# A change to a kernel

A Trainium2 kernel in Tile. Each change is traced through the code before it is run; then its result is given, and at the end why.

## The inputs

From the reference program:

~~~python
D_MODEL = 1024
BATCH = 1
SEQ = 1024
DEPTH = 1
HEAD_DIM = 64
A_GROUPS = 12
A_WIDTH = A_GROUPS * HEAD_DIM
A_CHUNK = 128
B_BLOCKS = 12
B_WIDTH = 768
B_BLOCK_DIM = B_WIDTH // B_BLOCKS
B_CONV = 4
RG_C = 8.0
C_HEADS = 12
C_WIDTH = C_HEADS * HEAD_DIM
C_CONFIGS = ((128, 1), (512, 4), (2048, 16))
ATT_BLOCK = 128
N_BUCKETS = 32
MAX_DISTANCE = 2048
N_BRANCH = 3
D_FF = 2816
FFN_CONV = 3
EPS = 1e-6
NEG_INF = -1e30
IN_COLS = 2 * A_WIDTH + 2 * B_WIDTH + 3 * C_WIDTH + N_BRANCH * D_MODEL
kernel_name = "hybrid_gated_parallel_mixers"
_first_inputs = setup_inputs
~~~

The reference program's inputs, by name, type and shape:

~~~text
x: float32 [1, 1024, 1024]
c: float32 [1, 1024]
w_ada: float32 [1, 1024, 6144]
b_ada: float32 [1, 6144]
norm1: float32 [1, 1024]
w_in: float32 [1, 1024, 8448]
a_ln: float32 [1, 768]
a_ws: float32 [1, 12, 128, 128]
a_bs: float32 [1, 12, 128]
b_conv_w: float32 [1, 4, 768]
b_conv_b: float32 [1, 768]
b_wa: float32 [1, 12, 64, 64]
b_ba: float32 [1, 768]
b_wx: float32 [1, 12, 64, 64]
b_bx: float32 [1, 768]
b_lam: float32 [1, 768]
rel_table: float32 [32, 12]
p_a: float32 [1, 768, 1024]
p_b: float32 [1, 768, 1024]
p_c: float32 [1, 768, 1024]
w_out: float32 [1, 1024, 1024]
norm2: float32 [1, 1024]
f_wgate: float32 [1, 1024, 2816]
f_wup: float32 [1, 1024, 2816]
f_conv_w: float32 [1, 3, 2816]
f_conv_b: float32 [1, 2816]
f_wdown: float32 [1, 2816, 1024]
final_norm: float32 [1024]
~~~

## The kernel

This version passes the check below. Parts that the changes do not touch are left out, as marked.

~~~python
import math
from collections import deque
from contextlib import ExitStack
import numpy as np
import concourse.bass as bass
import concourse.tile as tile
from concourse import mybir
from concourse._compat import with_exitstack
from concourse.masks import make_identity
F32 = mybir.dt.float32
F32R = mybir.dt.float32r
BF16 = mybir.dt.bfloat16
# ... lines 13 to 16 left out
P = 128
S = 1024
D = 1024
KD = D // P
NT = S // P
HALF = 512
W = 768
KW = W // P
NH = 12
HD = 64
# ... lines 27 to 57 left out
def trunk(ctx: ExitStack, tc: tile.TileContext, I: dict, out: bass.AP, dbg=None):
# ... lines 59 to 63 left out
        I[n] = I[n][0]
    x = I["x"]
    const = ctx.enter_context(tc.tile_pool(name="const", bufs=1))
    dram = ctx.enter_context(tc.tile_pool(name="dram", bufs=1, space=DRAM))
    ring = ctx.enter_context(tc.tile_pool(name="ring", bufs=1))
# ... lines 69 to 75 left out
    v_scr = dram.tile([S, W], F32, name="v_scr")
    av_scr = dram.tile([S, W], F32, name="av_scr")
    def rows_scr(name, n):
        return [dram.tile([P, S], F32, name=f"{name}{k}_scr") for k in range(n)]
    z_scr = {n: rows_scr(n, KW) for n in ("au", "bx", "bg")}
    qk_scr = {n: [dram.tile([2, HD, S], F32, name=f"{n}{h}_scr") for h in range(NH)]
              for n in "qk"}
# ... lines 83 to 102 left out
        raw = ring.tile([P] + shape, F32, tag="raw", bufs=4, name="raw")
# ... lines 104 to 112 left out
    def weight_combos(a11, a12, a21, a22, shape, engs=(pool, dve, pool, dve), l_engs=(dve, pool)):
        src = {"A11": a11, "A12": a12, "A22": a22}
        formed = {"S1": (a21, OP.add, a22), "S2": ("S1", OP.subtract, a11), "S3": (a11, OP.subtract, a21),
                  "S4": (a12, OP.subtract, "S2")}
# ... lines 117 to 126 left out
    ORDER = (("A11", "B11", "x"), ("A12", "B21", "y"), ("S1", "T1", "z"), ("S2", "T2", "x"), ("S3", "T3", "x"),
             ("A22", "T4", "w"), ("S4", "B22", "z"))
    def unit_evac(wn, banks, m0, m1):
        if wn == "A11":
            act.activation(m0[0], banks["x"], AF.Copy)
        elif wn == "A12":
            dve.tensor_tensor(m0[0], banks["y"], m0[0], op=OP.add)
        elif wn == "S2":
            act.activation(m0[1], banks["x"], AF.Copy)
        elif wn == "S3":
            act.activation(m1[0], banks["x"], AF.Copy)
            dve.tensor_tensor(m1[1], banks["z"], m1[0], op=OP.add)
        elif wn == "A22":
            dve.tensor_tensor(m1[0], m1[0], banks["w"], op=OP.subtract)
        elif wn == "S4":
            dve.tensor_tensor(m0[1], banks["z"], m0[1], op=OP.add)
    def unit_raw(v0, v1):
        return raw_tile(v0, [KD, P]), raw_tile(v1, [KD, P])
    def unit_ws(gb, tcomb, raws, m0, m1):
# ... lines 146 to 148 left out
        for wn, tn, bk in ORDER:
            wh, wl = get(wn)
# ... lines 151 to 160 left out
            unit_evac(wn, banks, m0, m1)
            yield
    def unit_plain(gb, tco, raws, m0, m1, order):
# ... lines 164 to 168 left out
        for i, h, hk in order:
# ... lines 170 to 180 left out
            if not fresh:
                dst = (m0, m1)[i][h]
                if i:
                    dve.tensor_copy(dst, banks[i, h])
                else:
                    act.activation(dst, banks[i, h], AF.Copy)
            yield
    def run(unit):
        for _ in unit:
            pass
    LA, LB, LOAD = 5, 4, 12
    class Unit:
# ... lines 193 to 196 left out
        def part(self, rel, name, blocks, shape):
            it = {"rel": rel}
            formed = {"S1": ("A21", OP.add, "A22"), "S2": ("S1", OP.subtract, "A11"), "S3": ("A11", OP.subtract, "A21"),
                      "S4": ("A12", OP.subtract, "S2")}
            def first():
                bl = blocks()
                if name in formed:
                    x_, op, y_ = formed[name]
                    bl[name] = ring_tmp(shape)
                    dve.tensor_tensor(bl[name], bl[x_], bl[y_], op=op)
                it["h"] = ring.tile([P] + shape, F32R, tag="wh", bufs=8, name="wh")
                act.activation(it["h"], bl[name], AF.Copy)
            def second():
                it["l"] = ring.tile([P] + shape, F32R, tag="wl", bufs=8, name="wl")
                dve.tensor_tensor(it["l"], blocks()[name], it["h"].bitcast(F32), op=OP.subtract)
            it["first"], it["second"] = first, second
            self.items.append(it)
            return it
    FIXED = [ORDER[i] for i in (0, 1, 2, 3, 6, 4, 5)]
    def evac_fixed(wn, banks, m0, m1):
        if wn == "S1":
            act.activation(m1[1], banks["z"], AF.Copy)
        elif wn == "S3":
            act.activation(m1[0], banks["x"], AF.Copy)
            dve.tensor_tensor(m1[1], banks["x"], m1[1], op=OP.add)
        else:
            unit_evac(wn, banks, m0, m1)
    def stream_ws(gb, tcomb, views, ot, post):
        u = Unit(views, [KD, P])
        bl, banks, out_ = {}, {}, []
        def blocks():
            if not bl:
                (r0, r1) = u.raws
                bl.update(A11=r0[:, :4, :], A12=r0[:, 4:, :], A21=r1[:, :4, :], A22=r1[:, 4:, :])
            return bl
        for i, (wn, tn, bk) in enumerate(FIXED):
            it = u.part(i, wn, blocks, [4, P])
            def mm(wn=wn, tn=tn, bk=bk, it=it):
                fresh = bk not in banks
                if fresh:
                    banks[bk] = gb(bk)
                j = 0
                for k in range(4):
                    th, tl = tcomb[tn][k]
                    for a, b in ((it["h"], th), (it["h"], tl), (it["l"], th)):
                        pe.matmul(banks[bk], a[:, k, :], b, start=(fresh and j == 0), stop=(j == 11),
                                  skip_group_check=True)
                        j += 1
            def evac(wn=wn):
                if not out_:
                    out_.extend(ot())
                m0, m1 = out_
                evac_fixed(wn, banks, (m0[:, 0], m0[:, 1]), (m1[:, 0], m1[:, 1]))
                return post(0, m0) if wn == "S4" else post(1, m1) if wn == "A22" else []
            u.slots.append((mm, evac))
        return u
    def stream_ts(gb, tcomb, views, ot, post):
        u = Unit(views, [4, 256])
        bls, banks, outs = [{}, {}], [{}, {}], [None, None]
        def blocks(p):
            if not bls[p]:
                bls[p].update(zip(("A11", "A12", "A21", "A22"), [r[:, 2 * p:2 * p + 2, :] for r in u.raws]))
            return bls[p]
        for i, (wn, tn, bk) in enumerate(FIXED):
            its = [u.part(2 * i + p, wn, lambda p=p: blocks(p), [2, 256]) for p in range(2)]
            for t2 in range(2):
                def mm(tn=tn, bk=bk, its=its, t2=t2):
                    fresh = bk not in banks[t2]
                    if fresh:
                        banks[t2][bk] = gb()
                    for i in range(2):
                        t = 2 * t2 + i
                        sl = slice(t * P, t * P + P)
                        j = 0
                        for k in range(4):
                            th, tl = tcomb[tn][k]
                            wh, wl = its[k // 2]["h"], its[k // 2]["l"]
                            for a, b in ((th, wh), (th, wl), (tl, wh)):
                                pe.matmul(banks[t2][bk][:, 256 * i:256 * i + 256], a[:, sl], b[:, k % 2, :],
                                          start=(fresh and i == 0 and j == 0), stop=(j == 11), skip_group_check=True)
                                j += 1
                def evac(wn=wn, t2=t2):
                    if outs[t2] is None:
# ... lines 280 to 286 stand in the diff
    def feed(*queues):
        for q in queues or (side, rest):
            while q:
                if next(q[0], StopIteration) is not StopIteration:
                    break
                q.popleft()
    class Stream:
        def __init__(self):
            self.todo, self.n, self.later, self.at = [], 0, {}, 0
        def add(self, u):
            for it in u.items:
                it["pos"] = self.n + it["rel"]
            self.todo += [(max(0, self.n - LOAD), 0, u.load)]
            self.todo += [(max(0, it["pos"] - LB), 1, it["second"]) for it in u.items]
            self.todo += [(max(0, it["pos"] - LA), 0 if it["pos"] < LA else 2, it["first"]) for it in u.items]
            self.todo += [(self.n + i, 3, mm) for i, (mm, _) in enumerate(u.slots)]
            self.todo += [(self.n + i, 5, evac) for i, (_, evac) in enumerate(u.slots)]
            self.n += len(u.slots)
        def call(self, marks=()):
            todo = self.todo + [(s_, -1, f) for s_, f in marks]
            todo += [(s_, 4, None) for s_ in range(self.n)]
            for s_, kind, f in sorted(todo, key=lambda x_: x_[:2]):
                if kind == 4:
                    feed()
                    for g in self.later.pop(s_, ()):
                        g()
                elif kind == 5:
                    for d, g in f():
                        self.later.setdefault(s_ + d, []).append(g)
                else:
                    f()
            while side or rest:
                feed()
            for s_ in sorted(self.later):
                for g in self.later[s_]:
                    g()
    def run_fed(unit):
        for _ in unit:
            feed()
    ps1 = ctx.enter_context(ExitStack())
    pp = ps1.enter_context(tc.tile_pool(name="ps1", bufs=1, space=PSUM))
    ppm = ps1.enter_context(tc.tile_pool(name="ps1m", bufs=1, space=PSUM, side="right"))
    def gb1(bk=None):
        return pp.tile([P, HALF], F32, tag="g", bufs=6, name="g")
    def mb1():
        return ppm.tile([P, HALF], F32, tag="m", bufs=2, name="m")
    x1 = ctx.enter_context(ExitStack())
    xc = {n: x1.enter_context(tc.tile_pool(name=f"xc1{n}", bufs=1, side="right"))
          for n in ("B11", "B21", "T1", "B22", "T4", "T3")}
# ... lines 336 to 343 stand in the diff
    init = st.enter_context(tc.tile_pool(name="init", bufs=1))
    crow = init.tile([8, P], F32, name="crow")
    nc.scalar.dma_start(crow, I["c"].rearrange("o (k p) -> (o k) p", p=P))
    xh_s = ctx.enter_context(ExitStack())
    xh = xh_s.enter_context(tc.tile_pool(name="xh", bufs=1, side="right"))
    early = {}
    def load_early(q):
        for k in range(0, KD, 2):
            for third, tag in ((1, "T3"), (0, "B22")):
                w = xc[tag].tile([P, 2, 256], F32, tag=tag, bufs=8, name="adaw")
                nc.sync.dma_start(w, kview(I["w_ada"], third * D + q * 256, 256, k * P, (k + 2) * P))
                early[third, q, k], early[third, q, k + 1] = w[:, 0], w[:, 1]
    def load_early_half():
        for third, tag in ((1, "T3"), (0, "B22")):
            for k in range(KD):
                w = xslot(xc, tag, F32, "adaw")
                nc.sync.dma_start(w, I["w_ada"][k * P:(k + 1) * P, third * D + HALF:(third + 1) * D])
                early[third, "h", k] = w
    xts = []
    for t in range(NT):
        xt = (init if t < 4 else xh).tile([P, D], F32, tag="xt", bufs=4, name="xt")
        nc.sync.dma_start(xt, x[t * P:(t + 1) * P, :])
        xts.append(xt)
    load_early(0)
    load_early(1)
    first = [unit_raw(kview(I["w_in"], COL["bx"] + j * P, P), kview(I["w_in"], COL["bx"] + (j + 1) * P, P))
             for j in (0, 2)]
    load_early_half()
    at = {}
    def row_block(parts, name):
        rows = init.tile([P, P], F32, tag="rows", bufs=1, name=name)
        pool.memset(rows, 0.0)
        r0 = 0
        for n_, ap in parts:
            nc.gpsimd.dma_start(rows[r0:r0 + ap.shape[0]], ap)
            at[n_] = r0
            r0 += ap.shape[0]
        return rows
    def vec(n_):
        return I[n_].rearrange("(k p) -> k p", p=P)
    def taps(n_):
        return I[n_].rearrange("j (k p) -> (j k) p", p=P)
    rows0 = row_block([("b_ada", vec("b_ada")), ("norm1", vec("norm1")), ("norm2", vec("norm2")),
                       ("b_conv_w", taps("b_conv_w")), ("b_conv_b", vec("b_conv_b")), ("b_ba", vec("b_ba")),
                       ("b_bx", vec("b_bx")), ("b_lam", vec("b_lam"))], "rows0")
    act.activation(crow, crow, AF.Silu)
    pt = mb1()
    pe.transpose(pt[:, :8], crow, ident[:8, :8])
    cond = const.tile([P, 8], F32, name="cond")
    dve.tensor_copy(cond, pt[:, :8])
    cpad = init.tile([P, 40], F32, name="cpad")
    dve.memset(cpad, 0.0)
    dve.tensor_copy(cpad[:, :8], cond)
    heads = init.tile([P, 1], F32, name="heads")
    dve.memset(heads, 0.0)
    for g in range(0, P, 32):
        dve.memset(heads[g:g + 1], 1.0)
    cols = []
    def to_cols(rows):
        pt = mb1()
        pe.transpose(pt[:, :P], rows, ident)
        col = const.tile([P, P], F32, name=f"cols{len(cols)}")
        dve.tensor_copy(col, pt[:, :P])
        cols.append(col)
    to_cols(rows0)
    def c0(n_, j=0, n=1):
        return cols[0][:, at[n_] + j:at[n_] + j + n]
    def c1(n_, j=0, n=1):
        return cols[1][:, at[n_] + j:at[n_] + j + n]
    def ada_part(pl, third, q):
        acc = pl.tile([P, 256], F32, tag="adaa", bufs=2, name="adaa")
        col = third * D + 256 * q
        for kh in range(2):
            wt = raw_tile(kview(I["w_ada"], col, 256, 512 * kh, 512 * kh + 512), [4, 256])
            for i in range(4):
                k = 4 * kh + i
                if k == 0:
# ... lines 421 to 424 left out
    def ada_cols(pl, dst, third, q):
# ... lines 426 to 429 left out
        dve.tensor_tensor(dst[:, 2 * q:2 * q + 2], pt[:, 0:2], c0("b_ada", 8 * third + 2 * q, 2), op=OP.add)
# ... lines 431 to 440 left out
    def block(tco, pl, name, kk, src, l_eng=pool, h_eng=None, pair=False):
# ... lines 442 to 448 left out
    def early_quarter(q):
# ... lines 450 to 458 left out
        for j in range(4):
            pe.matmul(pt[:, j:j + 1], acc[:, j * P:(j + 1) * P], heads, start=True, stop=True)
# ... lines 461 to 475 left out
    def modulate(eng, dst, src, k):
        if eng is act:
            act.activation(dst, src, AF.Identity, scale=mod1[:, 0, k:k + 1], bias=mod1[:, 1, k:k + 1])
        else:
            eng.tensor_scalar(dst, src, mod1[:, 0, k:k + 1], mod1[:, 1, k:k + 1], op0=OP.mult, op1=OP.add)
    xr = {}
    for k in range(0, KD, 2):
        pair = xc["T4"].tile([P, 2, HALF], F32, tag="T4", bufs=4, name="xr")
        xr[k, 0], xr[k + 1, 0] = pair[:, 0], pair[:, 1]
    for h in range(2):
        for i in range(4):
            t = 4 * h + i
            rs = rms(xts[t], init, init.tile([P, D], BF16, tag="t4", bufs=1, name="junk"))
            dve.tensor_scalar(xts[t], xts[t], rs, None, op0=OP.mult)
        for k in range(KD):
            pt = gb1()
            for i in range(4):
                pe.transpose(pt[:, i * P:(i + 1) * P], xts[4 * h + i][:, k * P:(k + 1) * P], ident)
            if h and k % 2 == 0:
                pair = init.tile([P, 2, HALF], F32, tag="xt", bufs=4, name="xr1")
                xr[k, 1], xr[k + 1, 1] = pair[:, 0], pair[:, 1]
            if k % 4:
                act.activation(xr[k, h], pt, AF.Copy)
            else:
                dve.tensor_copy(xr[k, h], pt)
        if h == 0:
            early_quarter(0)
    xh_s.close()
    xc["T2"] = x1.enter_context(tc.tile_pool(name="xc1T2", bufs=1, side="right"))
    for q in range(2):
        if q:
            early_quarter(q)
        for h in range(2):
            for k in (2 * q, 2 * q + 1):
                modulate(dve, xr[k, h], xr[k, h], k)
                if h:
                    hl = xslot(xc, "T2"), xslot(xc, "T2")
                    split_to(*hl, xr[k, 1], (dve, pool)[k % 2])
                    tcomb["B12"][k] = hl
                else:
                    block(tcomb, xc, "B11", k, xr[k, 0], (dve, pool)[k % 2])
    early_half()
    rows1 = row_block([("f_conv_w", taps("f_conv_w")), ("f_conv_b", vec("f_conv_b")), ("a_bs", I["a_bs"])], "rows1")
    to_cols(rows1)
    ms_ = [ot2(), ot2()]
    late_ = [(0, 0, 1), (1, 0, 1), (0, 1, 1)]
    orders = ([(0, 0, 0), (0, 1, 0), (1, 0, 0), (1, 1, 0)] + late_ + [(1, 1, 1)],
              [(0, 0, 0), (0, 1, 0), (1, 0, 0)] + late_ + [(1, 1, 0), (1, 1, 1)])
    last_bank = lambda i, h: mb1() if (i, h) == (1, 0) else gb1()
    units = [unit_plain(gb_, tcomb, r, [m0[:, h] for h in range(2)], [m1[:, h] for h in range(2)], o_)
             for r, (m0, m1), gb_, o_ in zip(first, ms_, (lambda i, h: gb1(), last_bank), orders)]
    def go(*js):
        for j in js:
            next(units[j])
    go(0, 0, 0, 0, 1, 1, 1)
    b11, b12 = [[xr[k, h] for k in range(4)] for h in range(2)]
    b21, b22 = [[xr[k, h] for k in range(4, KD)] for h in range(2)]
    for h, half in enumerate((b21, b22)):
        for kk in range(4):
            modulate((act if kk % 2 else dve) if h else dve, half[kk], half[kk], kk + 4)
            block(tcomb, xc, ("B21", "B22")[h], kk, half[kk], (pool, dve)[kk % 2])
        go(0, 0, 1, 1)
    run(units[1])
    for kk in range(4):
        t1 = xslot(xc, "T2", F32, "t1")
        dve.tensor_tensor(t1, b12[kk], b11[kk], op=OP.subtract)
        block(tcomb, xc, "T1", kk, t1, (dve, pool)[kk % 2])
    for kk in range(4):
        dve.tensor_tensor(b12[kk], b22[kk], b12[kk], op=OP.subtract)
        t2 = xslot(xc, "T3", F32, "t2")
        dve.tensor_tensor(t2, b12[kk], b11[kk], op=OP.add)
        block(tcomb, xc, "T2", kk, t2, (pool, dve)[kk % 2])
        t4 = init.tile([P, HALF], F32, tag="t4", bufs=1, name="t4") if kk == 3 else b21[kk]
        dve.tensor_tensor(t4, t2, b21[kk], op=OP.subtract)
        b21[kk] = t4
    for kk in range(4):
        block(tcomb, xc, "T3", kk, b12[kk], (pool, dve)[kk % 2])
    for kk in range(4):
        block(tcomb, xc, "T4", kk, b21[kk], (pool, dve)[kk % 2], pair=True)
    st.close()
    for j, mm in enumerate(ms_):
        for i, m in enumerate(mm):
            nc.scalar.dma_start(z_scr["bx"][2 * j + i], m.rearrange("p a b -> p (a b)"))
    def pair_views(col, j):
        return kview(I["w_in"], col + j * P, P), kview(I["w_in"], col + (j + 1) * P, P)
# ... lines 561 to 585 stand in the diff
            yield
        onehot = pl.tile([NB, 2, RW], F32, name="onehot")
        nc.gpsimd.dma_start(onehot, I["k_onehot"])
        rel = pl.tile([NB, NH], F32, name="rel")
        nc.gpsimd.dma_start(rel, I["rel_table"])
        relx = pl.tile([NB, NH, NB], F32, name="relx")
        addts = [pl.tile([P, RW], F32, tag="addt", bufs=2, name="addt") for _ in range(2)]
        for cfg, addt in enumerate(addts):
            nc.gpsimd.dma_start(addt, I["k_add"][:, cfg, :])
        for _ in range(3):
            yield
        dve.tensor_scalar(relx, rel[:, :, None].to_broadcast([NB, NH, NB]), -1.0, None, op0=OP.mult)
        for cfg in range(2):
            addt = addts[cfg]
            for g in range(3):
                pt = mb1()
                pe.matmul(pt[:, :RW], relx[:, 4 * g:4 * g + 4, :].rearrange("b h i -> b (h i)"), onehot[:, cfg, :],
                          start=True, stop=True)
                t = pl.tile([P, RW], F32, tag="btab", bufs=2, name="btab")
                yield
                dve.tensor_tensor(t, pt[:, :RW], addt, op=OP.add)
                nc.scalar.dma_start(b_scr[cfg * NH + 4 * g:cfg * NH + 4 * g + 4, :]
                                    .rearrange("h (i u) -> (h i) u", u=RW), t)
    def recurrence_consts(rg, res):
        lam = c0("b_lam", 0, KW)
        sp = rg.tile([P, KW], F32, name="sp")
        zz = rg.tile([P, KW], F32, name="zz")
        w_ = rg.tile([P, KW], F32, name="w_")
        w2 = rg.tile([P, KW], F32, name="w2")
        dve.tensor_scalar(zz, lam, -1.0, None, op0=OP.mult)
        dve.tensor_scalar(sp, zz, 0.0, None, op0=OP.max)
        dve.tensor_tensor(zz, zz, lam, op=OP.min)
        act.activation(zz, zz, AF.Exp)
        dve.tensor_scalar(w2, zz, 2.0, None, op0=OP.add)
        dve.reciprocal(w2, w2)
        dve.tensor_tensor(w_, zz, w2, op=OP.mult)
        dve.tensor_tensor(w2, w_, w_, op=OP.mult)
        dve.tensor_scalar(zz, w2, 2.0 / 19, 2.0 / 17, op0=OP.mult, op1=OP.add)
        yield
        for j in range(15, 0, -2):
            if j == 7:
                yield
            dve.tensor_tensor(zz, zz, w2, op=OP.mult)
            dve.tensor_scalar(zz, zz, 2.0 / j, None, op0=OP.add)
        dve.tensor_tensor(zz, zz, w_, op=OP.mult)
        dve.tensor_tensor(sp, sp, zz, op=OP.add)
        spp = rg.tile([P, KW], F32, name="spp")
        spn = rg.tile([P, KW], F32, name="spn")
        dve.tensor_scalar(spp, sp, 8.0, None, op0=OP.mult)
        dve.tensor_scalar(spn, sp, -8.0, None, op0=OP.mult)
        res += [spp, spn]
        yield
    def recurrence(rg, ct, res):
        def rt(tag, name):
            return rg.tile([P, S + 3], F32, tag=tag, bufs=1, name=name)
        rows = slice(ct * P, ct * P + P)
        xp = rt("xp", "xp")
        pool.memset(xp[:, :3], 0.0)
        nc.gpsimd.dma_start(xp[:, 3:], z_scr["bx"][ct])
        bd = rg.tile([P, 2, P], F32, tag="bd", bufs=1, name="bd")
        pool.memset(bd, 0.0)
        for g, wn in enumerate(("b_wa", "b_wx")):
            for b in range(2):
                nc.gpsimd.dma_start(bd[64 * b:64 * b + 64, g, 64 * b:64 * b + 64], I[wn][2 * ct + b])
        yield
        yield
        spp, spn = res
        xv = rt("xv", "xv")[:, :S]
        act.activation(xv, xp[:, 3:], AF.Identity, scale=c0("b_conv_w", 3 * KW + ct), bias=c0("b_conv_b", ct))
        yield
        for j in range(3):
            dve.scalar_tensor_tensor(xv, xp[:, j:j + S], c0("b_conv_w", j * KW + ct), xv, op0=OP.mult, op1=OP.add)
            yield
        rr = rt("rr", "rr")[:, :S]
        ii = rt("ii", "ii")[:, :S]
        for g, (dst, bn) in enumerate(((rr, "b_ba"), (ii, "b_bx"))):
            for h in range(2):
                pt = mb1()
                pe.matmul(pt, bd[:, g, :], xv[:, HALF * h:HALF * h + HALF], start=True, stop=True)
                act.activation(dst[:, HALF * h:HALF * h + HALF], pt, AF.Sigmoid, bias=c0(bn, ct))
            yield
        aa = rt("xp", "aa")[:, :S]
        th = rt("th", "th")[:, :S]
# ... lines 669 to 676 left out
        gg = rt("rr", "gg")[:, :S]
# ... lines 678 to 683 left out
        hs = rt("ii", "hs")[:, :S]
# ... lines 685 to 688 left out
    def spatial_gating(sg):
# ... lines 690 to 698 left out
        for _ in range(3):
# ... lines 700 to 717 left out
        def fetch_ct(ct, early):
# ... lines 719 to 727 left out
            else:
                uu = sg.tile([P, S], F32, tag="uu", bufs=1, name="uu")
# ... lines 730 to 733 left out
        for _ in range(3):
            yield
        for ct in range(KW):
# ... lines 737 to 752 left out
            for i in range(2):
                pt = mb1()
                pe.matmul(pt, wst[:, i, :], vs[:, :, HD * i:HD * i + HD], start=True, stop=True)
                act.activation(vs[:, :, HD * i:HD * i + HD], pt.rearrange("p (n c) -> p n c", c=HD), AF.Identity,
# ... lines 757 to 778 left out
    m0, m1 = ot2()
    run(unit_ws(gb1, tcomb, unit_raw(*pair_views(COL["bx"], 4)), (m0[:, 0], m0[:, 1]), (m1[:, 0], m1[:, 1])))
    for i, m in enumerate((m0, m1)):
        nc.scalar.dma_start(z_scr["bx"][4 + i], m.rearrange("p a b -> p (a b)"))
    def store_heads(name, c, j, t):
        for i in range(2):
            nc.scalar.dma_start(qk_scr[name][2 * j + i][c], t[HD * i:HD * i + HD, :])
    def split_heads(name, j, m, hlp):
        mf = m.rearrange("p a b -> p (a b)")
        h, l = [hlp().tile([P, S], F32R, tag="hl", bufs=3, name="hl") for _ in range(2)]
# ... lines 789 to 803 left out
    def project_heads(name, j, hlp):
        def post(i, m):
            return [(1, lambda: side.append(split_heads(name, j + i, m, hlp)))]
        return stream_ws(gb1, tcomb, pair_views(COL["c" + name], j), ot2, post)
    def late(ad):
# ... lines 809 to 818 left out
        for _ in range(3):
# ... lines 820 to 822 left out
            w = raws.pop(i)
            if k == 0:
                acc = ad.tile([P, HALF], F32, tag="adaa", bufs=1, name="adaa")
                dve.tensor_scalar(acc, w, cond[:, k:k + 1], None, op0=OP.mult)
            else:
                dve.scalar_tensor_tensor(acc, w, cond[:, k:k + 1], acc, op0=OP.mult, op1=OP.add)
            if k:
                yield
            if k < KD - 1:
                continue
            if a == 2:
                row = ad.tile([1, HALF], F32, tag="grow", bufs=1, name="grow")
                c = a * D + HALF * h
                nc.gpsimd.dma_start(row, I["b_ada"][c:c + HALF].rearrange("(o n) -> o n", o=1))
                yield
                pt = mb1()
                for q in range(2):
                    pe.matmul(pt[0:1, 256 * q:256 * q + 256], ones[:, 0:1], acc[:, 256 * q:256 * q + 256], start=(q == 0),
                              stop=(q == 1), skip_group_check=True)
                yield
                dve.tensor_tensor(row, row, pt[0:1, :], op=OP.add)
                nc.gpsimd.dma_start(g_rows[a][:, HALF * h:HALF * h + HALF], row)
            else:
                pt = mb1()
                for j in range(4):
                    pe.matmul(pt[:, j:j + 1], acc[:, j * P:(j + 1) * P], ones[:, 0:1], start=True, stop=True)
                yield
                dve.tensor_tensor(mod2[:, 4 - a, 4 * h:4 * h + 4], pt[:, 0:4], c0("b_ada", 8 * a + 4 * h, 4), op=OP.add)
        for q in range(2):
            scale_cols(mod2, "norm2", q)
    sched = ctx.enter_context(ExitStack())
    sched.enter_context(tc.manual_schedule(engines={mybir.EngineType[e] for e in "PE,Activation,DVE,Pool,SP".split(",")}))
    stream = Stream()
    marks = []
    pools = ExitStack()
    side_pool = {}
    def mark(f):
        marks.append((stream.n, f))
    def phase(open_, queues):
        def enter():
            while side or rest:
                feed()
            pools.close()
            for n in open_:
                side_pool[n] = pools.enter_context(tc.tile_pool(name=n, bufs=1))
            queues()
        mark(enter)
    def gate_units(*js):
        for j in js:
            stream.add(project(COL["z"], g_scr, AF.Sigmoid, j))
    def queue_recurrence():
        res = []
        side.append(recurrence_consts(side_pool["rg"], res))
        side.extend(recurrence(side_pool["rg"], ct, res) for ct in range(KW))
    phase(["bt"], lambda: side.append(bias_tables(side_pool["bt"])))
    for j in (0, 2):
        stream.add(project(COL["bg"], z_scr["bg"], AF.Gelu_apprx_tanh, j))
    phase(["rg"], queue_recurrence)
    stream.add(project(COL["bg"], z_scr["bg"], AF.Gelu_apprx_tanh, 4))
    for j in range(3):
        stream.add(project_rows(j))
        gate_units(2 * j)
    for j in range(0, KW, 2):
        stream.add(project(COL["au"], z_scr["au"], AF.Gelu_apprx_tanh, j))
    phase(["sg"], lambda: side.append(spatial_gating(side_pool["sg"])))
    gate_units(6, 8, 10, 12, 14, 16)
    phase(["hl", "ad"], lambda: rest.append(late(side_pool["ad"])))
    for name in "qk":
        for j in range(0, KW, 2):
            stream.add(project_heads(name, j, lambda: side_pool["hl"]))
    gate_units(18, 20)
    heads = {}
    def queue_heads():
        hd_s.enter_context(pools.pop_all())
        heads["hd"] = side_pool["hd"]
        heads[0] = load_head(0)
    hd_s = ctx.enter_context(ExitStack())
# ... lines 900 to 913 stand in the diff
            for q in range(4):
                if cfg == 0:
                    src = bass.AP(tensor=row.tensor, offset=row.offset + 127 - q, ap=[[RW - 4, 32], [1, 256]])
                else:
                    src = bass.AP(tensor=row.tensor, offset=row.offset + 127 - 32 * q, ap=[[RW - 1, 32], [1, 256]])
                nc.sync.dma_start(bt[32 * q:32 * q + 32, cfg, :], src)
        return qp, kh, kl, bt
    def turn_queries(qp):
        qd = heads["hd"].tile([P, S], F32R, tag="qd", bufs=1, name="qd")
        for j in range(0, S, HALF):
            act.activation(qd[:, j:j + HALF].rearrange("p (r c i) -> p r c i", r=4, c=4),
                           qp[:, j:j + HALF].bitcast(F32).rearrange("p (c r i) -> p r c i", r=4, c=4), AF.Copy)
        return qd
    phase(["hd"], queue_heads)
    gate_units(22)
    stream.call(marks)
    heads["qd"] = turn_queries(heads[0][0])
    head0 = heads[0]
    sched.close()
    x1.close()
    ps1.close()
    ps2 = ctx.enter_context(ExitStack())
    pq = {n: ps2.enter_context(tc.tile_pool(name=f"ps2{n}", bufs=1, space=PSUM)) for n in "gt"}
    ps2a = ctx.enter_context(ExitStack())
    pqa = {n: ps2a.enter_context(tc.tile_pool(name=f"ps2{n}", bufs=1, space=PSUM, side="right")) for n in "so"}
    def gbank(name="g"):
        return pq["g"].tile([P, HALF], F32, tag="g", bufs=2, name=name)
    def tbank(name="t"):
        return pq["t"].tile([P, HALF], F32, tag="t", bufs=2, name=name)
    def sbank(name="s"):
        return pqa["s"].tile([P, HALF], F32, tag="s", bufs=2, name=name)
    def obank(name="o"):
        return pqa["o"].tile([P, HALF], F32, tag="o", bufs=2, name=name)
    mp_s = ctx.enter_context(ExitStack())
    mrg = [mp_s.enter_context(tc.tile_pool(name=f"mrg{h}", bufs=1, side="right")) for h in range(2)]
    mp = mp_s.enter_context(tc.tile_pool(name="mp", bufs=1, side="right"))
    merged = [mp.tile([P, S], F32, tag="m", bufs=8, name="m") for _ in range(KD)]
    def oT(h):
        return mrg[h].tile([P, HALF], F32R, tag="oT", bufs=2 * KW, name="oT")
    def load_branch(b, h, ks):
        res = {}
        for k in ks:
            hh, ll = oT(h), oT(h)
            raw = ll.bitcast(F32)
            nc.sync.dma_start(raw, o_scr[b][k][:, HALF * h:HALF * h + HALF])
            split_to(hh, ll, raw, dve if b == "a" or k % 2 == 0 else pool)
            res[k, h] = (hh, ll)
        return res
    MORDER = [(0, 0), (1, 0), (0, 1), (1, 1)] + [(c, h) for c in range(2, 6) for h in range(2)] \
        + [(6, 0), (7, 0), (6, 1), (7, 1)]
    def merge(b, zi, emit, xs, then=None, k0=0, k1=KW, chunk=6):
        n = k1 - k0
        g = 3 if n > 4 else 2
        loaded = {}
        def load(co):
            gate = raw_tile(g_scr[zi * KD + co], [S])
            raw = raw_tile(kview(I["p_" + b], co * P, P, k0 * P, k1 * P), [n, P])
            ws = [ring_split(raw[:, p:min(p + g, n), :], [min(g, n - p), P], (dve, pool)[(p // g) % 2])
                  for p in range(0, n, g)]
            loaded[co] = (gate, ws)
        order = [(0, 0), (0, 1), (1, 0), (1, 1)] * (b == "a") + MORDER[4 * (b == "a"):]
        for at_, (co, h) in enumerate(order):
            for nxt, _ in order[at_:at_ + 2]:
                if nxt not in loaded:
                    load(nxt)
            gate, ws = loaded[co]
            sl = slice(HALF * h, HALF * h + HALF)
            pt = gbank("gp")
            j = 0
            for k in range(n):
                wh, wl = ws[k // g]
                xh, xl = xs[k0 + k, h]
                for a_, b_ in ((wh, xh), (wh, xl), (wl, xh)):
                    pe.matmul(pt, a_[:, k % g, :], b_, start=(j == 0), stop=(j == 3 * n - 1))
                    j += 1
                    if j == 3 * n:
                        emit(co, h, sl, pt, gate[:, sl])
# ... lines 991 to 999 left out
    def load_values(ap, hp, stat):
# ... lines 1001 to 1004 left out
        v23 = [ap.tile([P, 4, P], F32, tag="v23", bufs=3, name="v23") for _ in range(2)]
# ... lines 1006 to 1011 left out
    def head_steps(ap, h, pairs):
        hp, hh = divmod(h, 2)
        rows = slice(HD * hh, HD * hh + HD)
        st_ = {}
        pms = [None] * len(SLOTS)
        def load():
            st_["in"] = load_head(h) if h else head0
            if h == 0:
                st_["qd"] = heads["qd"]
# ... lines 1021 to 1025 left out
        def logits(s_):
            qp, kh, kl, bt = st_["in"]
# ... lines 1028 to 1032 left out
            for cfg, idx, nb in SLOTS[s_]:
                n = P * nb
                if cfg == 0:
                    lq = qp[:, P * idx:P * idx + P]
# ... lines 1037 to 1041 left out
                for kt in (kh, kl):
                    pe.matmul(sb[:, of:of + n], lq, kt[:, ks], start=(of == 0 and kt is kh), stop=(kt is kl),
                              skip_group_check=True)
                todo.append((cfg, idx, of, n))
# ... lines 1046 to 1090 left out
        def outputs(s_):
# ... lines 1092 to 1097 left out
            for cfg, idx, nb in SLOTS[s_]:
                j, r = divmod(idx, 4)
                for b in range(nb):
                    todo[j].append((cfg, idx, r, nb, b, i))
                    i += 1
            n = max(len(t) for t in todo)
            for m in range(n):
                for j in range(2):
# ... lines 1106 to 1109 left out
                    o_ = ob[HD * j:HD * j + HD]
# ... lines 1111 to 1117 left out
        def finish():
# ... lines 1119 to 1121 left out
            if hp < CSPLIT:
                os_ = ring_tmp([HALF])
                act.activation(tok(os_), ob, AF.Copy)
                for j in range(2):
                    nc.scalar.dma_start(o_scr["c"][hp][rows, HALF * j:HALF * j + HALF], os_[HD * j:HD * j + HD])
            else:
                for j in range(2):
# ... lines 1129 to 1131 left out
                    src = ob[HD * j:HD * j + HD]
# ... lines 1133 to 1155 left out
    with tc.tile_pool(name="att", bufs=1) as ap, tc.manual_schedule(engines={mybir.EngineType.PE}):
# ... lines 1157 to 1162 left out
        for _, _, f in sorted(steps, key=lambda x_: x_[:2]):
            f()
        for _ in fill:
# ... lines 1166 to 1171 left out
    mhl = [[(xslot(xc2m, mtag[k // 2], name="mh"), xslot(xc2m, mtag[k // 2], name="ml")) for _ in range(2)]
           for k in range(KD)]
    pc = []
    for q in range(4):
        raw = raw_tile(kview(I["p_c"], 256 * q, 256, CSPLIT * P, W), [KW - CSPLIT, 256])
        pc.append(ring_split(raw, [KW - CSPLIT, 256], (dve, pool)[q % 2]))
# ... lines 1178 to 1201 left out
    with ExitStack() as gl_s:
# ... lines 1203 to 1210 left out
        for h in range(2):
            x2 = [x2p[h].tile([P, D], F32, tag="x2", bufs=4, name="x2") for _ in range(4)]
            for i in range(4):
                nc.scalar.dma_start(x2[i], x[(4 * h + i) * P:(4 * h + i + 1) * P, :])
            for c in range(2):
                cs = slice(HALF * c, HALF * c + HALF)
                pts = [pwo.tile([P, HALF], F32, tag="wo", bufs=4, name="go") for _ in range(4)]
# ... lines 1218 to 1235 left out
            def mod_t(k, dst):
# ... lines 1237 to 1239 left out
                if k % 2:
                    act.activation(dst, pt, AF.Identity, scale=mod2[:, 0, k:k + 1], bias=mod2[:, 1, k:k + 1])
                else:
                    dve.tensor_scalar(dst, pt, mod2[:, 0, k:k + 1], mod2[:, 1, k:k + 1], op0=OP.mult, op1=OP.add)
# ... lines 1244 to 1248 left out
            else:
                xhi = [x2p[0].tile([P, 2, HALF], F32, tag="x2", bufs=4, name="xhi") for _ in range(4)]
                b12, b22 = [[t[:, i] for t in xhi] for i in range(2)]
                t1, t2 = [[xslot(xc2, "T3", F32, n) for _ in range(4)] for n in ("t1", "t2")]
# ... lines 1253 to 1261 left out
        for kk in range(4):
            sub(t1[kk], b12[kk], xlow[kk])
            block(tcomb2, xc2, "T1", kk, t1[kk], (dve, pool)[kk % 2])
            sub(t2[kk], b22[kk], t1[kk])
            sub(b12[kk], b22[kk], b12[kk])
        for kk in range(4):
            block(tcomb2, xc2, "T2", kk, t2[kk], (dve, pool)[kk % 2])
            sub(t2[kk], t2[kk], xlow[kk + 4])
        for kk in range(4):
            block(tcomb2, xc2, "T3", kk, b12[kk], (dve, pool)[kk % 2])
        for kk in range(4):
            block(tcomb2, xc2, "T4", kk, t2[kk], (dve, pool)[kk % 2])
# ... lines 1274 to 1279 left out
    def gate_row(pl):
# ... lines 1281 to 1287 left out
        for i in range(2 * KD):
            h, k = divmod(i, KD)
            fetch(i + 1)
            for _ in range(4):
# ... lines 1292 to 1298 left out
            for _ in range(3):
# ... lines 1300 to 1313 left out
    def conv(k, gp, ys):
        for i in range(2):
            f, y, g = k + KH * i, ys[i], gp[i]
            act.activation(y, g[:, 2:], AF.Identity, scale=c1("f_conv_w", 2 * KF + f), bias=c1("f_conv_b", f))
            for j in range(2):
                dve.scalar_tensor_tensor(y, g[:, j:j + S], c1("f_conv_w", j * KF + f), y, op0=OP.mult, op1=OP.add)
# ... lines 1320 to 1340 left out
    STEPS = (("x", "B11", "A11"), ("y", "B21", "A12"), ("z", "ta", "S1"), ("x", "tb", "S2"), ("z", "B22", "S4"),
             ("x", "tc", "S3"), ("x", "td", "A22"))
# ... lines 1343 to 1349 left out
    def down_load(tn, wn, k, raw=None):
        raw = ring.tile([P, 2, HALF], F32, tag="raw", bufs=4, name="raw") if raw is None else raw
        nc.sync.dma_start(raw[:, 0], token_rows(tn, k))
        if wn != "S3":
            nc.sync.dma_start(raw[:, 1], block_rows({"S1": "A21", "S2": "A11", "S4": "A12"}.get(wn, wn), k))
        return raw
    begun = []
    with (tc.tile_pool(name="ffg", bufs=1) as ffg, tc.tile_pool(name="ffy", bufs=1) as ffy,
          tc.tile_pool(name="ffu", bufs=1) as ffu, tc.tile_pool(name="ff", bufs=1) as ff):
        rest.append(gate_row(ff))
        for k in range(KH):
            gp = [ffg.tile([P, S + 2], F32, tag="gp", bufs=3, name="gp") for _ in range(2)]
            for g in gp:
                pool.memset(g[:, :2], 0.0)
            up = [ffu.tile([P, 2, HALF], F32, tag="up", bufs=3, name="up") for _ in range(2)]
            raws = [unit_raw(kview(w, k * P, P), kview(w, (KH + k) * P, P)) for w in (I["f_wgate"], I["f_wup"])]
            dst = [[(g[:, 2:2 + HALF], g[:, 2 + HALF:]) for g in gp], [(u[:, 0], u[:, 1]) for u in up]]
            if k == 0:
                order = [(i, h, hk) for h in range(2) for i in range(2) for hk in range(2)]
                gate, upper = [unit_plain(lambda i, h, bk=bk: gb3(bk if h else "x"), tcomb2, r, *d, order)
                               for bk, r, d in zip("zw", raws, dst)]
                for unit in (gate, upper):
                    for _ in range(4):
                        next(unit)
            else:
                gate, upper = [unit_ws(gb3, tcomb2, r, *d) for r, d in zip(raws, dst)]
# ... lines 1376 to 1378 left out
            ys = [ffy.tile([P, S], F32, tag="y", bufs=2, name="y") for _ in range(2)]
            side.append(conv(k, gp, ys))
# ... lines 1381 to 1385 left out
            side.append(down_tokens(k, up, ys))
# ... lines 1387 to 1389 left out
    dn = ctx.enter_context(tc.tile_pool(name="dn", bufs=1))
    sums = ctx.enter_context(tc.tile_pool(name="sums", bufs=1))
    lp = ctx.enter_context(tc.tile_pool(name="last", bufs=1))
    held, held3 = [[sums.tile([P, HALF], F32, tag=n, bufs=KH, name=n) for _ in range(KH)] for n in ("held", "held3")]
# ... lines 1394 to 1402 left out
    res = [dn.tile([P, D], F32, tag="res", bufs=NT, name="res") for _ in range(NT)]
    ms = [dn.tile([P, 2], F32, tag="ms2", bufs=NT, name="ms") for _ in range(NT)]
# ... lines 1405 to 1410 left out
    def at_slot(s_, kind, f):
        todo.append((max(0, s_), kind, f))
    def settle(d, t, sl):
        dve.tensor_tensor(d, d, g2b[:, sl], op=OP.mult)
        dve.tensor_tensor(res[t][:, sl], res[t][:, sl], d, op=OP.add)
    def square(t, dh):
        junk = dn.tile([P, HALF], BF16, tag="junk", bufs=2, name="junk")
        act.activation(junk, res[t][:, (lo, hi)[dh]], AF.Square, scale=1.0 / math.sqrt(D),
# ... lines 1419 to 1424 left out
    def finish(t):
        for dsl in (lo, hi):
            dve.scalar_tensor_tensor(res[t][:, dsl], res[t][:, dsl], ms[t][:, 0:1], fnb[:, dsl], op0=OP.mult,
                                     op1=OP.mult)
    def store(t):
        for dsl in (lo, hi):
            nc.sync.dma_start(out[0, t * P:(t + 1) * P, dsl], res[t][:, dsl])
    def row(si, k, need, slot, alone=False):
        _, tn, wn = STEPS[si]
        it = {}
        def load():
            if si == 0 and k < len(begun):
                it["raw"] = begun[k]
            elif alone:
                it["raw"] = down_load(tn, wn, k, lp.tile([P, 2, HALF], F32, tag="lraw", bufs=2, name="lraw"))
            else:
                it["raw"] = down_load(tn, wn, k)
            if wn == "S1":
                nc.sync.dma_start(held[k], block_rows("A22", k))
# ... lines 1444 to 1446 left out
        def high():
            raw = it["raw"]
            w = raw[:, 1]
            if wn == "S3":
                w = held3[k]
            elif wn in ("S1", "S2", "S4"):
                w = held[k]
                x_, op, y_ = {"S1": (raw[:, 1], OP.add, w), "S2": (w, OP.subtract, raw[:, 1]),
                              "S4": (raw[:, 1], OP.subtract, w)}[wn]
                dve.tensor_tensor(w, x_, y_, op=op)
            it["src"] = raw[:, 0], w
            it["h"] = [tile_("wh") for _ in range(2)]
            for h, src in zip(it["h"], it["src"]):
                act.activation(h, src, AF.Copy)
        def low():
            it["l"] = [tile_("wl") for _ in range(2)]
            for l, h, src in zip(it["l"], it["h"], it["src"]):
# ... lines 1464 to 1467 left out
        return lambda: [(h, l) for h, l in zip(it["h"], it["l"])]
    banks, cs = {}, {}
    def part(name):
        return [dn.tile([P, HALF], F32, tag="part", bufs=8, name=name) for _ in range(4)]
# ... lines 1472 to 1485 left out
    for si in range(7):
# ... lines 1487 to 1501 left out
        if si in settled:
            c, t0, dh = settled[si]
            for tp in range(4):
# ... lines 1505 to 1507 left out
                if dh:
                    at_slot(slot + 3 + tp, 4, lambda t=t: finish(t))
                    at_slot(slot + 4 + tp, 4, lambda t=t: store(t))
# ... lines 1511 to 1523 left out
    def last_settle(tp):
        d = dn.tile([P, HALF], F32, tag="part", bufs=8, name="c01")
        dve.tensor_tensor(d, banks["x"][tp], g2b[:, hi], op=OP.mult)
        dve.tensor_tensor(res[tp][:, hi], res[tp][:, hi], d, op=OP.add)
        square(tp, 1)
        finish(tp)
        store(tp)
# ... lines 1531 to 1535 left out
    for t in range(NT):
        at_slot(20 + 2 * t, 0, lambda t=t: nc.sync.dma_start(res[t], x2_scr[t]))
    for _, _, f in sorted(todo, key=lambda x_: x_[:2]):
# ... lines 1539 to 1543 left out
def kernel(**inputs):
# ... lines 1545 to 1553 left out
    out = nc.dram_tensor("out_0_dram", (1, S, D), F32, kind="ExternalOutput").ap()
# ... lines 1555 to 1558 left out
~~~

## The check

Each version is built for the chip and then run in the instruction-level simulator with its race detector on. The run must end, and the outputs must be finite and agree with the reference within bounds. A version can fail by a data race, a semaphore race, a deadlock, NaN or inf, wrong values, a read of memory that it has not written, or a refusal by the build. The simulator fills memory that was never written with NaN and refuses most reads of bytes that still belong to an earlier tile. Tile gives a tile its slot at its first write; tiles of one tag take their slots in the order in which the code first writes them, while other ready work may be reordered; a deadlock over slots is found when the kernel is built.

## Change 1, to the kernel above

~~~diff
--- before.py
+++ after.py
@@ -280,7 +280,7 @@
                         outs[t2] = ot()
                     m0, m1 = outs[t2]
                     evac_fixed(wn, banks[t2], (m0[:, 0], m0[:, 1]), (m1[:, 0], m1[:, 1]))
-                    return post(t2, m0, m1) if wn == "A22" else []
+                    return post(t2, 0, m0) if wn == "S4" else post(t2, 1, m1) if wn == "A22" else []
                 u.slots.append((mm, evac))
         return u
     side, rest = deque(), deque()
@@ -336,8 +336,7 @@
     wk_s = ctx.enter_context(ExitStack())
     wk = wk_s.enter_context(tc.tile_pool(name="wk", bufs=1))
     def ot2():
-        t = wk.tile([P, 2, 2, HALF], F32, tag="ot", bufs=2, name="ot")
-        return t[:, 0], t[:, 1]
+        return [wk.tile([P, 2, HALF], F32, tag="ot", bufs=4, name="ot") for _ in range(2)]
     def xslot(pl, tag, dt=F32R, name="xs"):
         return (pl[tag] if isinstance(pl, dict) else pl).tile([P, HALF], dt, tag=tag, bufs=8, name=name)
     st = ctx.enter_context(ExitStack())
@@ -561,25 +560,24 @@
     def project(col, dst, f, j):
         def post(i, m):
             flat = m.rearrange("p a b -> p (a b)")
-            return [(1, lambda: act.activation(flat, flat, f)), (2, lambda: nc.scalar.dma_start(dst[j + i], flat))]
+            d = 1 if i else 3
+            return [(d, lambda: act.activation(flat, flat, f)), (d + 1, lambda: nc.scalar.dma_start(dst[j + i], flat))]
         return stream_ws(gb1, tcomb, pair_views(col, j), ot2, post)
     def project_rows(j):
         cc = [512 * j, 512 * j + 256]
         dsts = [(v_scr, COL["cv"], c, None) if c < W else (av_scr, COL["av"], c - W, AF.Gelu_apprx_tanh) for c in cc]
         views = [kview(I["w_in"], col + c, 256, 512 * kh, 512 * kh + 512)
                  for (_, col, c, _) in dsts for kh in range(2)]
-        def post(t2, m0, m1):
+        def post(t2, i, m):
             def store(m, dst, c):
                 for h in range(2):
                     r0 = h * HALF + 2 * t2 * P
                     nc.scalar.dma_start(dst[r0:r0 + 2 * P, c:c + 256].rearrange("(a p) c -> p a c", p=P),
                                         m[:, h].rearrange("p (a c) -> p a c", a=2))
-            res = []
-            for m, (dst, _, c, f) in zip((m0, m1), dsts):
-                if f:
-                    res.append((1, lambda m=m, f=f: act.activation(m, m, f)))
-                res.append((2 if f else 1, lambda m=m, dst=dst, c=c: store(m, dst, c)))
-            return res
+            dst, _, c, f = dsts[i]
+            if f:
+                return [(1, lambda: act.activation(m, m, f)), (2, lambda: store(m, dst, c))]
+            return [(1, lambda: store(m, dst, c))]
         return stream_ts(gb1, tcomb, views, ot2, post)
     def bias_tables(pl):
         for _ in range(2):
@@ -900,14 +898,14 @@
     def load_head(h):
         if h % 2 == 0:
             qp = heads["hd"].tile([P, S], F32R, tag="qp", bufs=1, name="qp")
-            kk = heads["hd"].tile([P, 2, S], F32R, tag="qk", bufs=1, name="qk")
+            kk = [heads["hd"].tile([P, S], F32R, tag="qk", bufs=2, name="qk") for _ in range(2)]
         else:
-            qp, kk = [wk.tile([P, 2, S], F32R, tag="ot", bufs=2, name="qk") for _ in range(2)]
-            qp = qp[:, 0]
+            qp, *kk = [wk.tile([P, S], F32R, tag="ot", bufs=4, name="qk") for _ in range(3)]
         nc.gpsimd.dma_start(qp, qk_scr["q"][h].rearrange("c b s -> (c b) s"))
-        for i in range(2):
-            nc.gpsimd.dma_start(kk[HD * i:HD * i + HD], qk_scr["k"][h].rearrange("c b s -> b c s"))
-        kh, kl = kk[:, 0], kk[:, 1]
+        for c in range(2):
+            for i in range(2):
+                nc.gpsimd.dma_start(kk[c][HD * i:HD * i + HD], qk_scr["k"][h][c])
+        kh, kl = kk
         bt = heads["hd"].tile([P, 2, 256], F32, tag="bt", bufs=2, name="bt")
         for cfg in range(2):
             row = b_scr[cfg * NH + h:cfg * NH + h + 1, :]
~~~

### Trace

1. The hunks, in order.
 - `stream_ts` evac: `post(t2, m0, m1)` at A22 becomes `post(t2, 0, m0)` at S4 and `post(t2, 1, m1)` at A22.
 - `ot2`: one `[P, 2, 2, HALF]` tile with bufs=2 becomes two `[P, 2, HALF]` tiles, tag "ot", bufs=4.
 - `project`: the row-0 activation moves from delay 1 to 3 and its store from 2 to 4; row 1 stays at 1 and 2.
 - `project_rows`: `post` handles one half-unit and picks `dsts[i]`.
 - `load_head`: even heads take two `[P, S]` "qk" tiles (bufs=2); odd heads take three `[P, S]` "ot" tiles. K loads become four DMAs on gpsimd.

2. Is m0 complete at S4? FIXED is A11, A12, S1, S2, S4, S3, A22. A11 writes m0[0], A12 adds to m0[0], S1 writes m1[1], S2 writes m0[1], and S4 does `dve.tensor_tensor(m0[1], banks["z"], m0[1])`. S3 writes m1[0] and updates m1[1]; A22 finishes m1[0]. Nothing touches m0 after S4, so the early post sees final data. Both banks' reads are unchanged.

3. Rows mapping in `project_rows`. The old `zip((m0, m1), dsts)` paired m0 with dsts[0] and m1 with dsts[1]; `dsts[i]` with i = 0, 1 does the same. For j=1, dsts[0] is v at c=512 with f None and dsts[1] is av at c=0 with Gelu. `dst, c, f, m` are locals of one call, so the lambdas do not share a late-bound loop variable. For t2=1 the row offset is still `h * HALF + 256`. The stored view of `m[:, h]` is 512 wide, split to [2, 256], matching the DRAM side.

4. Slots of "ot" in the 7-slot stream. The queues are in program order here, so a first write that needs a release issued later on its own queue would deadlock. Unit u starts at slot 0: m0 is first written at 0 and m1 at 2 (S1). S4 at 4 puts the m0 activation at 4+3=7 and its store at 8; A22 at 6 puts the m1 activation at 7 and its store at 8. Kind 4 runs before kind 5. Unit u+1 writes m0 at 7 and m1 at 9, and unit u+2 writes m0 at 14. Slot 7 has three tiles live; by slot 9 the stores of u are already issued. No first write waits for later code.

5. The 14-slot units. After a `project` at 0..6, the rows unit first writes m0 of t2=0 at 7, m0 of t2=1 at 8, m1 of t2=0 at 7+4=11, and m1 of t2=1 at 12. Tiles three and four need the project's tiles, whose stores were issued at 8. Its m0 posts come at S4, relative slots 8 and 9, so their stores are issued by 11; m1 posts at 12 and 13, stores by 15. The next unit starts at relative 14 and 16 and takes the two m0 slots. The unit after it, at 21, takes an m1 slot. First-write order differs from the tile() order (m0, m1, m0, m1), but slots are assigned at the first write, so this is harmless.

6. Head units. `project_heads` keeps its delay of 1 and `split_heads` gets the same m0 and m1 at the same slots. The old code wanted a whole 8 KiB tile free at slot 14, both halves released; now one half is wanted at 14 and the other at 16. The demand is weaker even though the body of `split_heads` is left out.

7. Does delaying row 0 let a DRAM read precede its write in code order? For bg: j=0 stores at 8; j=2 rows 2 and 3 at 7+8=15; j=4 row 4 at 14+8=22 (was 20), row 5 at 22. The "rg" phase enters at 14; `recurrence_consts` uses feeds 14 to 16, and `recurrence` 0 begins about 17. Each recurrence yields at least eight printed times, so row 2 is needed after slot 30 and row 4 after that. The stores precede the reads.

8. For au: if "sg" enters at N, row 4 is stored at N+1 instead of N-1, row 5 at N+1 as before. `spatial_gating` has two three-yield waits near its start and walks ct upward. The lines that fetch uu are left out; a fetch of row 4 within the first feed is not shown. Rows 0 to 3 are stored by N-6. g_scr is first read in `merge`, far later. v_scr and av_scr stores only move earlier.

9. Code before the stream. `ms_ = [ot2(), ot2()]` takes four tiles, all four slots. The next `m0, m1 = ot2()` follows the four `nc.scalar.dma_start(z_scr["bx"]...)` in code, which release them. `m.rearrange(...)` is now called on a tile rather than a slice; `pt.rearrange("p (n c) -> p n c", c=HD)` already does that on an `mb1()` tile. Unpacking a list works in each caller, `out_.extend(ot())` included.

10. `load_head`. `qp, *kk` of three tiles gives qp and a list of two; `kh, kl = kk` keeps object identity, so `kt is kh` and `kt is kl` still mark start and stop. Old `kk[:, 0]` held c=0 on both partition halves; now `kk[c][HD*i:...]` from `qk_scr["k"][h][c]`, [64, S] into [64, S], does the same for i=0, 1. All 128 partitions of both tiles are written before `kt[:, ks]` reads them. These DMAs write float32r from float32, which the Trainium skill's DMA page counts as a cast, allowed from GpSimd only; they stay on `nc.gpsimd`.

11. Slots in attention. Even heads: two "qk" tiles, bufs=2, each freed by the previous even head's reads. Odd heads: three of four "ot" slots; head 3's q takes the spare, and its two K tiles wait on head 1's tiles, a subset of what the former two-tile version waited for. Bytes: "ot" 4*4096 = 16384 as 2*8192 before; "qk" 2*4096 = 8192 as before. No growth.

12. Weighing. No finding survived. The riskiest new access is the later store of z_scr row 0 against its readers; for bg, the store slots and the recurrences' yields counted in step 7 close it, and for au the ct order makes it likely, with the fetch lines unseen. Slot reuse is closed by the stores at slot 8, ahead of m1's first write at 9. The forecast is a pass.

Verdict before the run: it passes the check (chance of passing: 93 in 100).

### Result

The version passed the check.

## Why change 1 passed

A near version deadlocked:

~~~text
DeadlockException: Deadlock detected!
Tile raw_3619 (needed by I-3620, InstDMACopy from kernel.py::104) is waiting for a slot of tag 'raw' (without tag= or offset=, a tile's tag is its name) of pool 'ring' (bufs=4); all of that tag's slots are held by raw_3143, raw_3388, raw_3390, raw_3617.
Tile ot_3587 (needed by I-3589, InstActivation from kernel.py::131) is waiting for a slot of tag 'ot' (without tag= or offset=, a tile's tag is its name) of pool 'wk' (bufs=4); all of that tag's slots are held by ot_3101, ot_3102, ot_3138, ot_3139.
If the tiles on a line above must be live at the same time, raise bufs= for their tag or give some of them another tag.
[cut]
~~~

From that version to this one:

~~~diff
--- before.py
+++ after.py
@@ -576,7 +576,6 @@
                                         m[:, h].rearrange("p (a c) -> p a c", a=2))
             dst, _, c, f = dsts[i]
-            d = (6 if t2 == 0 else 5) if i == 0 else (2 if t2 == 0 else 1)
             if f:
-                return [(d, lambda: act.activation(m, m, f)), (d + 1, lambda: store(m, dst, c))]
+                return [(1, lambda: act.activation(m, m, f)), (2, lambda: store(m, dst, c))]
             return [(1, lambda: store(m, dst, c))]
         return stream_ts(gb1, tcomb, views, ot2, post)
~~~

The place most easily broken is slot reuse of tag "ot" after `project_rows(2)`, where both halves have Gelu, so all four tiles wait for an activation and a store.

In `stream_ts`, S4 evacuates at relative slots 8 and 9, A22 at 12 and 13. With `return [(1, lambda: act.activation(m, m, f)), (2, lambda: store(m, dst, c))]` the m0 stores are issued at 10 and 11. The next unit's first write, `act.activation(m0[0], banks["x"], AF.Copy)` at 14, finds a slot whose release is already issued.

The near version's `d` was 6, 5, 2 and 1. All four activations fell on 14 and all four stores on 15. At 14 the A11 evacuation follows on the Activation queue, which `tc.manual_schedule` keeps in code order, and the stores that free its slot are `nc.scalar` DMAs behind it. The message fits: I-3589, an InstActivation, needs ot_3587 while ot_3101, ot_3102, ot_3138 and ot_3139 hold all four slots. The raw_3619 wait is likely a consequence.

The rule comes from the code's ordering and the message: a first write must not precede, on its own ordered queue, the instruction that frees its slot.

On a chip. No chip run of this version is shown, and a pass in the simulator leaves that open.

The trace in hindsight. Step 5 decided it: m0 stores "issued by 11", the next unit at relative 14.

Step 8's "v_scr and av_scr stores only move earlier" holds in that no store moves later, but it is loose: only the m0 stores move, by four slots (with Gelu, t2=0, 14 to 10); the m1 stores stay where they were (with Gelu, at 14 and 15). Its "two three-yield waits" is a guess, since the first loop's body is left out.

Step 12 cites "stores at slot 8, ahead of m1's first write at 9", the 7-slot case; the tight case is the 14-slot unit of step 5. Steps 6 and 8 rest partly on left-out lines. The pass settles, for the simulator, the slot order and the au row 4 doubt.

To carry over. When delays of deferred activations and stores change in a manually scheduled stream, tabulate for each pool tag the slot where every release is issued against the next unit's first write, taking the unit type that holds most tiles and includes the extra activation.
